# A change to a kernel

A Trainium2 kernel in raw Bass. Each change is traced through the code before it is run; then its result is given, and at the end why.

## The inputs

From the reference program:

~~~python
D_MODEL = 1024
BATCH = 1
SEQ = 512
DEPTH = 1
CHUNK = 64
SSD_DIM = D_MODEL
SSD_HEAD_DIM = 64
SSD_HEADS = SSD_DIM // SSD_HEAD_DIM
SSD_NGROUPS = 2
SSD_STATE = 128
SSD_CONV = 4
POOL_DIM = D_MODEL
POOL_WINDOWS = (2, 4, 8, 16)
POOL_GROUPS = len(POOL_WINDOWS)
POOL_GROUP_DIM = POOL_DIM // POOL_GROUPS
MIX_DIM = SSD_DIM + POOL_DIM
CONV_DIM = SSD_DIM + 2 * SSD_NGROUPS * SSD_STATE
IN_DIM = SSD_DIM + CONV_DIM + SSD_HEADS + POOL_DIM
D_FF = 2816
NORM_EPS = 1e-6
kernel_name = "hybrid_ssd_pool_macaron_block"
_drawn_inputs = setup_inputs
def setup_inputs(seed: int = 0) -> dict:
    key = jax.random.key(seed)
    ks = jax.random.split(key, 24)
    f32 = jnp.float32
    def nrm(k, shape, scale):
        return jax.random.normal(k, shape, f32) * scale
    def gain(k, shape):
        return 1.0 + 0.05 * jax.random.normal(k, shape, f32)
    L = DEPTH
    dt0 = jnp.exp(jax.random.uniform(ks[9], (L, SSD_HEADS), f32) * (math.log(0.1) - math.log(1e-3)) + math.log(1e-3))
    dt_bias = dt0 + jnp.log(-jnp.expm1(-dt0))
    return {
        "x": jax.random.normal(ks[0], (BATCH, SEQ, D_MODEL), f32),
        "ffn1_norm": gain(ks[1], (L, D_MODEL)),
        "ffn1_w_gate": nrm(ks[2], (L, D_MODEL, D_FF), D_MODEL ** -0.5),
        "ffn1_w_up": nrm(ks[3], (L, D_MODEL, D_FF), D_MODEL ** -0.5),
        "ffn1_w_down": nrm(ks[4], (L, D_FF, D_MODEL), D_FF ** -0.5),
        "mix_norm": gain(ks[5], (L, D_MODEL)),
        "w_in": nrm(ks[6], (L, D_MODEL, IN_DIM), D_MODEL ** -0.5),
        "conv_w": nrm(ks[7], (L, SSD_CONV, CONV_DIM), SSD_CONV ** -0.5),
        "conv_b": nrm(ks[8], (L, CONV_DIM), 0.02),
        "dt_bias": dt_bias,
        "a_log": jnp.log(jax.random.uniform(ks[10], (L, SSD_HEADS), f32, 1.0, 16.0)),
        "d_skip": gain(ks[11], (L, SSD_HEADS)),
        "ssd_norm": gain(ks[12], (L, SSD_DIM)),
        "pool_w": nrm(ks[13], (L, POOL_GROUPS, POOL_GROUP_DIM, POOL_GROUP_DIM), POOL_GROUP_DIM ** -0.5),
        "pool_scale": gain(ks[14], (L, POOL_DIM)),
        "w_out": nrm(ks[15], (L, MIX_DIM, D_MODEL), MIX_DIM ** -0.5),
        "ffn2_norm": gain(ks[16], (L, D_MODEL)),
        "ffn2_w_gate": nrm(ks[17], (L, D_MODEL, D_FF), D_MODEL ** -0.5),
        "ffn2_w_up": nrm(ks[18], (L, D_MODEL, D_FF), D_MODEL ** -0.5),
        "ffn2_w_down": nrm(ks[19], (L, D_FF, D_MODEL), D_FF ** -0.5),
        "final_norm": gain(ks[20], (D_MODEL,)),
    }
def setup_inputs(seed=0):
    import zlib
    import numpy as np
    out = dict(_drawn_inputs(seed))
    spreads = {}
    factors = {'conv_b': 4.047, 'ffn2_norm': 3.817}
    for name, (base, spread) in spreads.items():
        noise = np.random.default_rng([zlib.crc32(name.encode()), seed]).standard_normal(out[name].shape)
        drawn = base * np.exp(spread * noise) if base else spread * noise
        out[name] = __import__('jax').numpy.asarray(drawn.astype(out[name].dtype))
    for name, factor in factors.items():
        out[name] = (out[name] * factor).astype(out[name].dtype)
    return out
~~~

## The kernel

This version passes the check below. Parts that the changes do not touch are left out, as marked.

~~~python
from contextlib import ExitStack
import numpy as np
import concourse.bass as bass
from concourse import mybir
F32 = mybir.dt.float32
F32R = mybir.dt.float32r
ALU = mybir.AluOpType
ACT = mybir.ActivationFunctionType
P = 128
S = 512
D = 1024
DK = D // P
# ... lines 13 to 15 left out
HEADS = 16
# ... lines 17 to 22 left out
NC = S // CH
# ... lines 24 to 29 left out
PAD = 16
RING = 4
ROW_RING = 4
UB = 8
# ... lines 34 to 37 left out
KH = UB // 2
WARM = (4, 4, 3)
LAST = 2
COLUMNS = DK - LAST
# ... lines 42 to 48 stand in the diff
        self.kind, self.raw, self.tile, self.part = kind, raw, tile, part
        self.quad, self.group, self.d = quad, group, d
class Quad:
    def __init__(self, ffn, tile, base, raw, chained):
        self.ffn, self.tile, self.base, self.raw, self.chained = ffn, tile, base, raw, chained
        self.last = False
PARTS = 7
A11, SUM1, SUM2, A12, SUM3, SUM4, A22 = range(PARTS)
QUADS = []
def ffn_items(f, m0):
    items, raw = [], 0
    for g in range(3):
        tile, end, chained = GROUP_T0[g], GROUP_T0[g] + GROUP_TILES[g], False
        while tile < end:
            if tile < DIRECT_TILES[f]:
                for part in range(2):
                    items.append(Item("direct", raw, tile=tile, part=part))
# ... lines 66 to 81 left out
M_MIX = M_FFN1 + len(FFN1)
# ... lines 83 to 87 left out
U_OUTP = U_POOL + 2
U_OUTS = U_OUTP + DK
M_FFN2 = M_MIX + U_OUTS + DK
# ... lines 91 to 96 left out
DIRECT_SEEN = (0, DIRECT_TILES[0])
# ... lines 98 to 104 left out
    it = ffn_item(n)
    return it is not None and it.kind == "product" and it.part == 0
def raw_uses():
    landings, frees, count, last = {}, {}, [0] * RAW, [0] * RAW
    def use(key, slot, done):
        count[slot] += 16
        landings[key] = (slot, count[slot])
        frees[key] = last[slot]
        last[slot] = done
    for f in range(2):
        for i, it in enumerate(ITEMS[f]):
            n = START[f] + i
            if it.kind != "product":
                use((f, it.raw), it.raw % RAW, n + 1)
            elif it.part == 0:
                for j in range(4):
                    use((f, it.raw + j), (it.raw + j) % RAW, n + (SUM4, A22)[j // 2] + 1)
        if f == 0:
            for u in range(U_OUTS + DK):
                use(("mix", u), u % RING, M_MIX + u + 1)
    return landings, frees
LANDED, FREE = raw_uses()
def token_major(f, it):
# ... lines 128 to 133 stand in the diff
R_PS = R_SSDN + DK
R_ALL = R_PS + DK
POOL_BANKS = (1, 0, 2, 3, 4, 5, 6, 7)
SCRATCH = ("dt", "b0", "b1", "acs", "col", "x0", "x1", "x2", "x3", "state00", "state01", "state02",
           "x4", "x5", "x6", "x7", "state10", "state11", "state12", "stat0", "stat1")
SC = {name: i for i, name in enumerate(SCRATCH)}
U_ORDER = (6, 7, 4, 5, 2, 3, 0, 1)
SPLIT_AT = (12, 14, 15)
def cols(tile):
    return slice(tile * S, (tile + 1) * S) if isinstance(tile, int) else bass.ds(tile * S, S)
def block(tile):
    return slice(tile * P, (tile + 1) * P) if isinstance(tile, int) else bass.ds(tile * P, P)
def one(i):
    return slice(i, i + 1) if isinstance(i, int) else bass.ds(i, 1)
def build(nc, t, out):
    with ExitStack() as ctx:
# ... lines 150 to 153 left out
        whi = sb("w_hi_part", [P, RING, UB, P], F32R)
        wlo = sb("w_lo_part", [P, RING, UB, P], F32R)
        xT = sb("xT", [P, DK * S])
# ... lines 157 to 187 left out
        raw = nc.alloc_sbuf_tensor_at("w_raw", [P, RAW, UB, P], F32, offset=first_raw)
# ... lines 189 to 244 left out
        PB = [ctx.enter_context(nc.psum_tensor(f"bank{i}", [P, S], F32)) for i in range(8)]
        landed = [sem(f"landed{i}") for i in range(RAW)]
        w_hi, w_lo = sem("w_hi"), sem("w_lo")
        unit_done = sem("unit_done")
# ... lines 249 to 252 left out
        x_in, x_ready = sem("x_in"), sem("x_ready")
        par_T, par_ready = sem("par_T"), sem("par_ready")
        xg_hi, xg_lo = sem("xg_hi"), sem("xg_lo")
# ... lines 256 to 265 left out
        b12_ready, t_own, t_hi, t_lo, neg_ready = (
            sem("b12_ready"), sem("t_own"), sem("t_hi"), sem("t_lo"), sem("neg_ready"))
# ... lines 268 to 306 left out
        w_out = t["w_out"][0].rearrange("(k p) f -> p k f", p=P)
        pool_w = t["pool_w"][0].rearrange("g (k p) f -> p (g k) f", p=P)
        Z0, C0, T0, V0 = 0, D, D + CONV, D + CONV + HEADS
        def normed(p):
            pairs = [(xghi[:, cols(d)], xglo[:, cols(d)]) for d in range(KH)]
            hi, lo = mix_upper if p == 1 else ffn_upper
            pairs += [(hi[:, cols(d)], lo[:, cols(d)]) for d in range(KH)]
            return [h for h, _ in pairs], [l for _, l in pairs]
        def tiles_of(hi, lo, count):
            return [hi[:, cols(d)] for d in range(count)], [lo[:, cols(d)] for d in range(count)]
        def slot(m):
            return m % RING
# ... lines 319 to 332 left out
        def w_landed(engine, key):
            slot, count = LANDED[key]
            engine.wait_ge(landed[slot], count)
# ... lines 336 to 339 left out
        def pool_output(engine, q):
            if q % 4 == 3:
                engine.wait_ge(unit_done, M_MIX + U_POOL + q // 4 + 1)
# ... lines 343 to 346 left out
        def _(sp):
            def fetch(key, src, blocks=UB, width=P):
                slot = LANDED[key][0]
                if FREE[key]:
                    sp.wait_ge(w_lo, FREE[key])
                if key[0] == 1 and slot >= RING:
                    sp.wait_ge(unit_done, M_FFN2)
# ... lines 354 to 356 left out
                sp.dma_start(dst, src).then_inc(landed[slot], 16)
# ... lines 358 to 377 left out
            def half_weight(m, h):
                ks = slice(h * (UB // 2), (h + 1) * (UB // 2))
                sp.dma_start(raw[:, m, ks, :], (wg, wu)[m % 2][0][:, ks, block(m // 2)]).then_inc(
# ... lines 381 to 406 left out
            def mix_fetch(u, src, **how):
                fetch(("mix", u), src, **how)
                if u == ACS_AT:
                    sp.wait_ge(scr_read, SC["acs"] + 1)
                    sp.dma_start(acs_dram[:, :], acsT[0:HEADS, :]).then_inc(acs_out, 16)
                if u == ACS_AT + 1:
                    sp.wait_ge(acs_out, 16)
                    for h in range(ROW_RING):
                        decay_row(h)
                if ROW_RING <= u - ROW_AT < HEADS:
                    decay_row(u - ROW_AT)
                if u >= PAIR_AT and (u - PAIR_AT) % 2 == 0 and u - PAIR_AT < HEADS:
                    pair_row((u - PAIR_AT) // 2)
# ... lines 420 to 424 left out
            mix_fetch(U_DT, w_in[:, :, T0:T0 + P])
            for i, tile in enumerate(CONV_ORDER):
                mix_fetch(U_CONV + i, w_in[:, :, C0 + tile * P:C0 + (tile + 1) * P])
            for i in range(DK):
                mix_fetch(U_Z + i, w_in[:, :, Z0 + i * P:Z0 + (i + 1) * P])
            for i, tile in enumerate(U_ORDER):
                mix_fetch(U_U + i, w_in[:, :, V0 + tile * P:V0 + (tile + 1) * P])
            for i in range(2):
# ... lines 433 to 440 stand in the diff
                sp.wait_ge(out_act, c + 1)
                sp.dma_start(out[0, block(c), :], xtok[:, c, :]).then_inc(out_landed, 16)
            sp.wait_ge(out_landed, 16 * NC)
        @blk.gpsimd
        def _(pool):
# ... lines 446 to 464 left out
            def sum_squares(p, adds=DK):
                pool.wait_ge(rstd_ready, p)
                pool.memset(sumsq[:, :], 0.0).then_inc(sum_own, 1)
                def add(d, e):
                    pool.wait_ge(sq_ready, d + (DK * (p - 1) + 1))
                    pool.wait_ge(sum_own, d + (sums_before(p) + 1))
                    pool.tensor_tensor(sumsq[:, :], sumsq[:, :], sq[:, e, :], ALU.add).then_inc(sum_own, 1)
# ... lines 472 to 476 left out
            def scale_gate(q, i, h, done, ready):
                pool.wait_ge(done, q + 1)
                gate = post[:, q % 2, i, 0:HALF]
                pool.tensor_tensor(gate, gate, rstd[:, half(h)], ALU.mult).then_inc(ready, 1)
# ... lines 481 to 489 left out
            pool.wait_ge(unit_done, M_MIX)
# ... lines 491 to 501 left out
            for i in range(CT):
# ... lines 503 to 507 left out
                pool.tensor_tensor(conv[:, i % 2, PAD:], conv[:, i % 2, PAD:], ebuf[:, i % 2, :],
                                   ALU.add).then_inc(conv_sum, 1)
# ... lines 510 to 512 left out
            for h in range(HEADS):
                if h < 4:
                    state_input(4 + h)
                if h >= DK:
# ... lines 517 to 521 left out
                    for step in range(doublings(i)):
                        add = pool.tensor_tensor(conv[:, step % 2, PAD:], src[:, PAD:],
                                                 src[:, PAD - shift:PAD + S - shift], ALU.add)
                        if step < doublings(i) - 1:
                            sums += 1
                            add.then_inc(pool_own, 1)
                            pool.wait_ge(pool_own, sums)
                        else:
                            add.then_inc(win_ready, 1)
# ... lines 531 to 534 left out
            for j in range(DK):
                pool.wait_ge(ysq_ready, j + 1)
                pool.wait_ge(ysum_own, 2 + j)
                pool.tensor_tensor(cbuf[:, j // 4, :], cbuf[:, j // 4, :], ebuf[:, j % 2, :], ALU.add).then_inc(ysum_own, 1)
            for j in range(DK):
                pool.wait_ge(grstd_ready, j // 4 + 1)
                pool.tensor_tensor(xsT[:, cols(j)], xsT[:, cols(j)], cbuf[:, j // 4, :], ALU.mult).then_inc(yn_ready, 1)
# ... lines 542 to 545 left out
        def _(act):
            def convert(n):
                it = ffn_item(n)
                if n >= RING:
                    act.wait_ge(unit_done, n - RING + 1)
                if it is None:
                    u = n - M_MIX
                    w_landed(act, ("mix", u))
                    cols_used = LOW if u == U_DT else P
                    act.activation(whi[:, slot(n), :, 0:cols_used], raw[:, u % RING, :, 0:cols_used],
                                   ACT.Copy).then_inc(w_hi, 1)
                elif it.kind == "product":
                    q, f = it.quad, QUADS[it.quad].ffn
                    if it.part in (A11, A22):
                        for j in range(2):
                            w_landed(act, (f, it.raw + j + 2 * (it.part == A22)))
                    elif it.part != A12:
                        act.wait_ge(sum_ready[{SUM1: 1, SUM2: 2, SUM3: 3, SUM4: 4}[it.part]], q + 1)
                    act.activation(split(whi, n), weight(q, it.part), ACT.Copy).then_inc(w_hi, 1)
                else:
# ... lines 566 to 573 stand in the diff
                act.wait_ge(rstd_ready, p)
                act.wait_ge(x_ready, d + (DK * p + 1))
                act.wait_ge(sum_own, d + sums_before(p))
                act.activation(sq[:, e, :], x, ACT.Square).then_inc(sq_ready, 1)
            def rms(p):
                act.wait_ge(stat_ready, p + 1)
                act.activation(sq[:, 0, :], PB[6][:, :], ACT.Sqrt, bias=eps[:, 0:1], scale=1.0 / D).then_inc(std_ready, 1)
            def direct_post(f, it):
                seen = DIRECT_SEEN[f] + it.tile + 1
                if it.part == 0:
                    act.wait_ge(g_scaled, seen)
                    act.activation(gbuf[:, it.tile % 2, :], gbuf[:, it.tile % 2, :], ACT.Silu).then_inc(g_silu, 1)
                else:
# ... lines 587 to 593 stand in the diff
                act.wait_ge(t_own, 4 * (KH * f + j + 1))
                act.activation(thi[:, :, j, :], t32[:, j, :, :], ACT.Copy).then_inc(t_hi, 1)
            def copy_product(q, part, i, bank, ready, reader):
                act.wait_ge(unit_done, QUADS[q].base + part + 1)
                if q >= 2:
                    act.wait_ge(reader, q - 1)
                act.wait_ge(t_lo, KH * (QUADS[q].ffn + 1))
                act.activation(post[:, q % 2, i, :], PB[bank][:, :], ACT.Copy).then_inc(ready, 1)
# ... lines 602 to 611 left out
            def split_act(q, e):
# ... lines 613 to 617 left out
                act.activation(acthi[:, cols((QUADS[q].tile + e) % UB)], act32[:, e, :], ACT.Copy).then_inc(act_hi, 1)
            def ffn(f, last):
                items, m0 = ITEMS[f], START[f]
                converted = m0 + RING + 2 * (f == 0)
                for r, it in enumerate(items):
# ... lines 623 to 628 left out
                    if it.kind == "product" and it.part == SUM2:
                        copy_product(q, SUM1, 1, 2, p5_read, act22_ready)
                    if it.kind == "product" and it.part == A12:
                        copy_product(q, SUM2, 2, q % 2, u2_read, act0_ready)
                    if chained and it.part == SUM1:
                        silu_odd(q - 1)
                    if before is not None and before.kind == "direct":
                        direct_post(f, before)
                    if converted <= n + 3 < M_FFN2 + len(FFN2):
                        convert(n + 3)
                    if chained and it.part == A11:
                        silu_even(q - 1)
                    if chained and it.part == SUM2:
                        split_act(q - 1, 0)
                    if chained and it.part == SUM3:
# ... lines 644 to 651 stand in the diff
                        split_act(q, 0)
                        split_act(q, 1)
                    if it.kind == "down" and it.group == 2 and it.d:
                        last(it.d - 1)
# ... lines 656 to 661 left out
            def first_hi_half(m, h):
                act.wait_ge((half_landed, landed)[h][m], 16)
                ks = slice(h * (UB // 2), (h + 1) * (UB // 2))
                act.activation(whi[:, m, ks], raw[:, m, ks], ACT.Copy).then_inc((first_hi, w_hi)[h], 1)
            def tile_hi(d):
                norm_hi(0, d, R_N1)
# ... lines 668 to 709 left out
            M = M_MIX
# ... lines 711 to 748 left out
            def split_hi(i):
# ... lines 750 to 755 left out
                for k in range(2):
                    act.wait_ge(pooled_ready, 2 * i + k + 1)
                    act.activation(splits[i][0][k][:, :], pooled[:, cols(U_ORDER[2 * i + k])], ACT.Copy).then_inc(sp_hi, 1)
# ... lines 759 to 776 left out
            for j in range(DK):
                act.activation(zT[:, cols(j)], zT[:, cols(j)], ACT.Silu).then_inc(sz_ready, 1)
            for j in range(DK):
# ... lines 780 to 782 left out
                act.activation(ebuf[:, j % 2, :], xsT[:, cols(j)], ACT.Square).then_inc(ysq_ready, 1)
                if j % 4 == 3:
                    convert(M + U_OUTP + j // 4 + RING)
            convert(M + U_OUTP + 2 + RING)
            convert(M + U_OUTP + 3 + RING)
            for g in range(GROUPS):
                n = SC[f"stat{g}"]
                act.wait_ge(scr_ready, n + 1)
                act.activation(cbuf[:, g, :], PB[2 + n % 2][:, :], ACT.Sqrt,
                               bias=eps[:, 0:1], scale=1.0 / (HG * HD)).then_inc(grms_ready, 1)
            for i in range(4):
                for j in (2 * i, 2 * i + 1):
                    act.wait_ge(yn_ready, j + 1)
# ... lines 796 to 810 stand in the diff
                    act.dma_start(gain_out[:, :], t["final_norm"].partition_broadcast(P)).then_inc(gain_landed, 16)
                if d < COLUMNS:
                    square(3, d, d % 2, xnew[:, d % 2, :])
                if d == 1:
                    for i in range(LAST):
                        act.wait_ge(rest_in, i + 1)
                        act.activation(xtok[:, :, block(COLUMNS + i)], PB[2 + i][:, :].rearrange("p (c f) -> p c f", c=NC),
# ... lines 818 to 834 left out
        def _(dve):
# ... lines 836 to 840 left out
            def convert(n):
                it = ffn_item(n)
                dve.wait_ge(w_hi, n + 1)
                if it is None and n == M_MIX + U_DT:
                    dve.tensor_tensor(whi[:, slot(n), :, LOW:2 * LOW], raw[:, U_DT % RING, :, 0:LOW],
                                      whi[:, slot(n), :, 0:LOW].bitcast(F32), ALU.subtract).then_inc(w_lo, 1)
                elif it is not None and it.kind == "product":
                    dve.tensor_tensor(split(wlo, n), weight(it.quad, it.part), split(whi, n).bitcast(F32),
                                      ALU.subtract).then_inc(w_lo, 1)
                else:
                    blocks = GROUP_TILES[it.group] if it is not None and it.kind == "down" else UB
# ... lines 852 to 859 stand in the diff
            def inverse(p):
                dve.wait_ge(std_ready, p + 1)
                dve.reciprocal(rstd[:, :], sq[:, 0, :]).then_inc(rstd_ready, 1)
                dve.wait_ge(rstd_ready, p + 1)
            def direct_post(f, it, n):
                seen, e = DIRECT_SEEN[f] + it.tile + 1, it.tile % 2
                dve.wait_ge(unit_done, n + 1)
                if it.part == 0:
                    dve.tensor_tensor(gbuf[:, e, :], PB[it.raw % 4][:, :], rstd[:, :], ALU.mult).then_inc(g_scaled, 1)
                else:
                    dve.wait_ge(g_silu, seen)
                    dve.tensor_tensor(act32[:, e, :], PB[it.raw % 4][:, :], gbuf[:, e, :], ALU.mult).then_inc(act_ready, 1)
            def act_low(f, tile, e):
                dve.wait_ge(act_hi, FT * f + tile + 1)
                local = tile % UB
                dve.tensor_tensor(actlo[:, cols(local)], act32[:, e, :], acthi[:, cols(local)].bitcast(F32),
                                  ALU.subtract).then_inc(act_lo, 1)
            def combine(f, j, gain):
                c = 4 * (KH * f + j)
                low, high = xT[:, cols(j)], xT[:, cols(j + KH)]
                g0, g4, neg4 = par[:, one(gain + j)], par[:, one(gain + KH + j)], neg_gain[:, f, KH + j:KH + j + 1]
                dve.wait_ge(b12_ready, KH * f + j + 1)
                def term(i, x, scalar, other, op):
                    dve.scalar_tensor_tensor(out=t32[:, j, i, :], in0=x, scalar=scalar, in1=other,
                                             op0=ALU.mult, op1=op).then_inc(t_own, 1)
                term(0, low[:, 0:HALF], g0, b12[:, j, :], ALU.subtract)
                term(2, high[:, HALF:S], g4, b12[:, j, :], ALU.subtract)
                dve.wait_ge(t_own, c + 1)
                term(1, high[:, HALF:S], neg4, t32[:, j, 0, :], ALU.subtract)
                dve.wait_ge(t_own, c + 3)
                term(3, high[:, 0:HALF], neg4, t32[:, j, 1, :], ALU.subtract)
            def combine_low(f, j):
                dve.wait_ge(t_hi, KH * f + j + 1)
                dve.tensor_tensor(tlo[:, :, j, :], t32[:, j, :, :], thi[:, :, j, :].bitcast(F32),
                                  ALU.subtract).then_inc(t_lo, 1)
            def first_sum(q):
                for j in (2, 3):
                    w_landed(dve, (QUADS[q].ffn, QUADS[q].raw + j))
                if q:
                    before = QUADS[q - 1].base + SUM4 + 1
                    dve.wait_ge(w_lo, before)
                dve.tensor_tensor(weight(q, SUM1), weight(q, SUM3), weight(q, A22), ALU.add).then_inc(sum_ready[1], 1)
            def second_sum(q):
                for j in (0, 1):
                    w_landed(dve, (QUADS[q].ffn, QUADS[q].raw + j))
                if q:
                    dve.wait_ge(w_lo, QUADS[q - 1].base + SUM2 + 1)
                    dve.wait_ge(sum_ready[4], q)
                dve.wait_ge(sum_ready[1], q + 1)
                dve.tensor_tensor(weight(q, SUM2), weight(q, A11), weight(q, SUM1), ALU.add).then_inc(sum_ready[2], 1)
            def third_sum(q):
                dve.wait_ge(sum_ready[1], q + 1)
                dve.wait_ge(sum_ready[2], q + 1)
                dve.tensor_tensor(weight(q, SUM3), weight(q, A11), weight(q, SUM3), ALU.add).then_inc(sum_ready[3], 1)
            def fourth_sum(q):
                dve.wait_ge(w_lo, QUADS[q].base + SUM1 + 1)
                dve.wait_ge(sum_ready[2], q + 1)
                dve.tensor_tensor(weight(q, SUM4), weight(q, A12), weight(q, SUM2), ALU.add).then_inc(sum_ready[4], 1)
            def gather(q, part, i, bank, read, ready):
                dve.wait_ge(unit_done, QUADS[q].base + part + 1)
                dve.wait_ge(read, q + 1)
                c = post[:, q % 2, i, :]
                dve.tensor_tensor(c, c, PB[bank][:, :], ALU.add).then_inc(ready, 1)
            def gate21(q):
                dve.wait_ge(unit_done, QUADS[q].base + A22 + 1)
# ... lines 925 to 940 left out
            def added(use):
# ... lines 942 to 944 left out
                else:
                    dve.wait_ge(x_ready, DK * (1 + 2 * f) + d + 1)
# ... lines 947 to 953 left out
            def update(f, g, d, last):
                uses = 3 * DK * f + DK * g + d + 1
                dve.wait_ge(unit_done, down_item(f, g, d) + 1)
                down_scaled(f, g, d)
                dve.wait_ge(d_read, uses)
                if g < 2:
                    dve.tensor_tensor(xT[:, cols(d)], upd[:, d % 2, :], xT[:, cols(d)], ALU.add).then_inc(part_done, 1)
                else:
                    last(d)
            def ffn(f, last):
                items, m0 = ITEMS[f], START[f]
                converted = m0 + RING + 2 * (f == 0)
                for r, it in enumerate(items):
# ... lines 967 to 983 left out
                    if before is not None and before.kind == "direct":
                        direct_post(f, before, n - 1)
                    if before is not None and before.kind == "down" and not token_major(f, before):
                        update(f, before.group, before.d, last)
                    if starts_quad(n + 3):
                        first_sum(ffn_item(n + 3).quad)
                    if starts_quad(n + 2):
                        second_sum(ffn_item(n + 2).quad)
                    if converted <= n + 2 < M_FFN2 + len(FFN2):
                        convert(n + 2)
                    if before is not None and before.kind == "direct" and before.part:
                        act_low(f, before.tile, before.tile % 2)
                    if f == 0 and it.kind == "direct" and it.raw >= RING:
                        j = it.raw - RING
                        if j == 0:
                            combine(0, 2, R_N1)
# ... lines 1000 to 1007 stand in the diff
                        act_low(f, QUADS[q - 1].tile, 0)
                        act21(q - 1)
                    if chained and it.part == A12:
                        act22(q - 1)
                    if chained and it.part == SUM4:
                        act_low(f, QUADS[q - 1].tile + 1, 1)
                    if starts_quad(n + 1):
                        third_sum(ffn_item(n + 1).quad)
                    if it.kind == "down" and it.d == 0:
# ... lines 1017 to 1021 left out
            def move(d):
                dve.wait_ge(x_in, d + 1)
                dve.tensor_copy(xT[:, cols(d)], PB[4 + d % 4][:, :]).then_inc(x_ready, 1)
# ... lines 1025 to 1068 left out
            dve.tensor_scalar(neg_gain[:, 1, :], par[:, R_N2:R_N2 + DK], -1.0, None, ALU.mult).then_inc(neg_ready, 1)
            def last1(d):
                dve.tensor_tensor(xT[:, cols(d)], upd[:, d % 2, :], xT[:, cols(d)], ALU.add).then_inc(x_ready, 1)
# ... lines 1072 to 1078 left out
            M = M_MIX
# ... lines 1080 to 1082 left out
            def project(q, dst):
                dve.wait_ge(unit_done, M + q + 1)
# ... lines 1085 to 1110 left out
            def state(g, c):
# ... lines 1112 to 1115 left out
                else:
# ... lines 1117 to 1121 left out
                    dve.tensor_tensor(prev[:, g, c, :], prev[:, g, c, :], bank[:, :], ALU.add).then_inc(scr_read, 1)
# ... lines 1123 to 1135 left out
            def skip(p):
# ... lines 1137 to 1139 left out
                dve.scalar_tensor_tensor(out=xsT[:, cols(p)], in0=xsT[:, cols(p)],
                                         scalar=skip_col[:, p:p + 1], in1=PB[6 + p % 2][:, :],
                                         op0=ALU.mult, op1=ALU.add).then_inc(carried, 1)
                dve.wait_ge(carried, 2 * p + 2)
                later = xsT[:, p * S + CH:(p + 1) * S]
                dve.tensor_tensor(later, later, cbuf[:, p % 2, CH:], ALU.add).then_inc(y_read, 1)
# ... lines 1146 to 1166 left out
            dve.tensor_scalar(dtfm[:, :], dtfm[:, :], dt_bias[:, 0:1], None, ALU.add).then_inc(dt_fm_ready, 1)
# ... lines 1168 to 1224 left out
            for h in range(HEADS):
# ... lines 1226 to 1232 left out
                else:
                    u = h - DK
                    dve.wait_ge(unit_done, M + m + 1)
# ... lines 1236 to 1261 left out
            for g in range(4):
# ... lines 1263 to 1269 left out
                if g % 2:
                    convert(M + U_POOL + g // 2 + RING)
            for j in range(DK):
                dve.wait_ge(sz_ready, j + 1)
                dve.tensor_tensor(xsT[:, cols(j)], xsT[:, cols(j)], zT[:, cols(j)], ALU.mult).then_inc(yg_ready, 1)
            for d in range(DK):
                dve.wait_ge(unit_done, M + U_OUTP + d + 1)
                dve.tensor_tensor(xT[:, cols(d)], PB[(U_OUTP + d) % 2][:, :], xT[:, cols(d)], ALU.add).then_inc(proj_read, 1)
                if d >= 4:
                    for j in (2 * (d - 4), 2 * (d - 4) + 1):
                        dve.wait_ge(mix_hi, j + 1)
                        dve.scalar_tensor_tensor(out=mixlo[:, cols(j)], in0=xsT[:, cols(j)],
                                                 scalar=par[:, R_SSDN + j:R_SSDN + j + 1],
                                                 in1=mixhi[:, cols(j)].bitcast(F32),
                                                 op0=ALU.mult, op1=ALU.subtract).then_inc(mix_lo, 1)
                convert(M + U_OUTP + d + RING)
                if d == 3:
# ... lines 1287 to 1304 stand in the diff
                                  gain_out[:, block(d)].unsqueeze(1).to_broadcast([P, NC, P]), ALU.mult).then_inc(tok_read, 1)
            def last2(d):
                if d >= 2:
                    dve.wait_ge(sq_ready, d + (2 * DK - 1))
# ... lines 1309 to 1313 left out
                dve.tensor_tensor(xnew[:, d % 2, :], upd[:, d % 2, :], xT[:, cols(d)], ALU.add).then_inc(x_ready, 1)
# ... lines 1315 to 1317 left out
            def chunk_update(c):
                dve.wait_ge(chunk_done, c + 1)
                dve.scalar_tensor_tensor(out=xtok[:, c, COLUMNS * P:], in0=PB[c][:, 0:LAST * P],
                                         scalar=tok_half[:, c:c + 1], in1=xtok[:, c, COLUMNS * P:],
                                         op0=ALU.mult, op1=ALU.add).then_inc(chunk_x, 1)
# ... lines 1323 to 1338 left out
            dve.tensor_scalar(tok_part[:, :], PB[4][:, 0:NC], 1.0 / D, EPS, ALU.mult, ALU.add).then_inc(tbias, 1)
# ... lines 1340 to 1344 left out
        def _(pe):
            def products(bank, m, i, blocks, hi, lo, first=True, last=True, ready=None,
                         order=None, midway=None):
                pe.wait_ge(w_hi, i * RING + (m + 1))
                pe.wait_ge(w_lo, i * RING + (m + 1))
                s = slot(m)
                for n, k in enumerate(order or range(blocks)):
                    if midway and n == blocks // 2:
                        midway()
                    if ready:
                        pe.wait_ge(ready[0], ready[1] + n + 1)
                    h, l = hi[k], lo[k]
                    w, wl = whi[:, s, k, :], wlo[:, s, k, :]
                    pe.matmul(bank, w, h, start=first and n == 0, stop=False)
                    pe.matmul(bank, w, l, start=False, stop=False)
                    mm = pe.matmul(bank, wl, h, start=False, stop=last and n == blocks - 1)
                mm.then_inc(unit_done, 1)
            def stat(p):
                pe.wait_ge(sum_own, sums_before(p) + DK + 1)
                pe.matmul(PB[6][:, :], ones[:, :], sumsq[:, :], start=True, stop=True).then_inc(stat_ready, 1)
            def direct(f, it, n):
# ... lines 1366 to 1372 stand in the diff
                    d = k + KH * (part != A11)
                    return hi[d][:, half(part == SUM4)], lo[d][:, half(part == SUM4)]
                i = {SUM1: 0, SUM2: 1, SUM3: 2, A22: 3}[part]
                return thi[:, i, k, :], tlo[:, i, k, :]
            def product(f, it, n):
                q, part = it.quad, it.part
                bank = PB[{SUM1: 2, SUM4: 2, A12: 3}.get(part, q % 2)]
                opens = part in (A11, SUM1, A12)
                local = q - (0, DIRECT_QUADS)[f]
                tile = DIRECT_SEEN[f] + DIRECT_TILES[f] - 2
                if part == A11 and local < 2:
                    pe.wait_ge((g_scaled, act_ready)[q % 2], tile + 1)
                if part == A11 and local >= 2:
                    pe.wait_ge(act21_ready, q - 1)
                if part == SUM1:
                    if local == 0:
# ... lines 1389 to 1391 left out
                if part == A12:
                    if local == 0:
# ... lines 1394 to 1399 left out
                    pe.wait_ge(u2_read, q + 1)
                if part == SUM4:
                    pe.wait_ge(p5_read, q + 1)
                if part == A22:
# ... lines 1404 to 1420 stand in the diff
                if first:
                    uses = 3 * DK * f + DK * g + d
                    if uses >= 2:
                        pe.wait_ge(d_read, uses - 1)
# ... lines 1425 to 1427 left out
                bank, s = PB[4 + d % 2][:, :], slot(n)
                for k in ks:
                    h, l = acthi[:, cols(k)], actlo[:, cols(k)]
                    pe.matmul(bank, whi[:, s, k, :], h, start=first and k == ks[0], stop=False)
                    pe.matmul(bank, whi[:, s, k, :], l, start=False, stop=False)
                    mm = pe.matmul(bank, wlo[:, s, k, :], h, start=False, stop=last and k == ks[-1])
                if last:
                    mm.then_inc(unit_done, 1)
            def ffn(f, behind=None):
                items, m0 = ITEMS[f], START[f]
                for r, it in enumerate(items):
# ... lines 1439 to 1448 stand in the diff
                        final = it.group == 2 and behind is not None
                        if it.d == 0:
                            down_part(f, it, n, early, True, False)
                            down_part(f, items[r + 1], n + 1, early, True, False)
                            down_part(f, it, n, late, False, True)
                        elif it.d == 1:
                            down_part(f, it, n, late, False, True)
                        elif not final:
                            down_part(f, it, n, range(tiles), True, True)
                        elif it.d < COLUMNS:
# ... lines 1459 to 1473 left out
            def x_tile(d):
# ... lines 1475 to 1477 left out
                if d >= 4:
                    pe.wait_ge(x_ready, d - 3)
                for c in range(NC):
                    mm = pe.transpose(PB[4 + d % 4][:, block(c)], xload[:, c, block(d)], ident[:, :])
                mm.then_inc(x_in, 1)
            def part(m, *ks):
# ... lines 1484 to 1486 left out
                for k in ks:
                    pe.wait_ge(xg_hi, k + 1)
                    pe.matmul(bank, whi[:, m, k, :], normed(0)[0][k], start=k == 0, stop=False)
                for k in ks:
                    pe.wait_ge(xg_lo, k + 1)
                    pe.matmul(bank, whi[:, m, k, :], normed(0)[1][k], start=False, stop=False)
                pe.wait_ge((first_lo, w_lo)[h], m + 1)
                for k in ks:
                    mm = pe.matmul(bank, wlo[:, m, k, :], normed(0)[0][k], start=False, stop=k == DK - 1)
                if ks[-1] == DK - 1:
                    mm.then_inc(unit_done, 1)
# ... lines 1498 to 1517 left out
            pe.wait_ge(x_ready, DK)
# ... lines 1519 to 1525 left out
            M = M_MIX
# ... lines 1527 to 1534 left out
            def chunks_to_tokens(bank, src, width=P, off=0, rows=P):
                for c in range(NC):
                    mm = pe.transpose(bank[:, off + c * width:off + (c + 1) * width], src[:, block(c)],
                                      ident[0:rows, 0:rows])
                return mm
            def x_to_tokens(j):
                pe.wait_ge(silu_done, 4 + j + 1)
                chunks_to_tokens(scratch(SC[f"x{j}"]), xsT[:, cols(j)]).then_inc(scr_ready, 1)
# ... lines 1543 to 1546 left out
            def scan(tile):
# ... lines 1548 to 1560 left out
                for c in range(1, NC):
                    mm = pe.matmul(PB[4 + tile % 2][:, block(c)], prev[:, g, c - 1, block(q)], cT[:, g, block(c)],
                                   start=True, stop=True)
                mm.then_inc(y_done, 2)
# ... lines 1565 to 1567 left out
            def dt_unit():
# ... lines 1569 to 1572 left out
                for k in range(UB):
# ... lines 1574 to 1576 left out
                    pe.wait_ge(xg_lo, DK + k + 1)
# ... lines 1578 to 1581 left out
                    if k:
                        mm = pe.matmul(bank, pair, normed(1)[0][k], start=False, stop=k == UB - 1)
                mm.then_inc(unit_done, 1)
# ... lines 1585 to 1587 left out
            for i in range(CT):
                m = U_CONV + i
                project(m, midway=first_states if m == 12 else None)
                if m == 2:
# ... lines 1592 to 1594 left out
                    for c in range(NC):
                        mm = pe.matmul(bank[:, c * HEADS:(c + 1) * HEADS], dtfm[:, block(c)], fold[:, :],
                                       start=True, stop=True)
                    mm.then_inc(scr_ready, 1)
# ... lines 1599 to 1601 left out
                if m == 5:
                    pe.wait_ge(a_ready, 1)
                    bank = scratch(SC["acs"])
                    for c in range(NC):
                        mm = pe.matmul(bank[0:HEADS, block(c)], a2[:, c, :], causal[:, :], start=True, stop=True)
                    mm.then_inc(scr_ready, 1)
# ... lines 1608 to 1614 left out
                if m == 10:
                    for g in range(GROUPS):
                        for c in range(NC):
                            mm = pe.matmul(PB[4 + g][:, block(c)], bT[:, g, block(c)], cT[:, g, block(c)],
                                           start=True, stop=True)
                        mm.then_inc(g_mm, 1)
# ... lines 1621 to 1633 left out
            for g in range(4):
# ... lines 1635 to 1639 left out
                hi, lo = splits[g]
                for d in range(2):
# ... lines 1642 to 1646 left out
                    for k in range(2):
# ... lines 1648 to 1650 left out
                        mm = pe.matmul(bank, wlo[:, slot(m), b, :], hi[k][:, :], start=False, stop=k == 1)
                    mm.then_inc(unit_done if q % 4 == 3 else pool_mm, 1)
            for d in range(DK):
                if d >= 2:
                    pe.wait_ge(proj_read, U_POOL + d - 1)
                products(PB[(U_OUTP + d) % 2][:, :], M + U_OUTP + d, 0, UB, *normed(1),
                         ready=(pool_lo, 0) if d == 0 else None, order=U_ORDER if d == 0 else None)
# ... lines 1658 to 1662 left out
            for d in range(DK):
                pe.wait_ge(x_ready, d + (2 * DK - 1))
                products(PB[4 + d % 2][:, :], M + U_OUTS + d, 0, UB, *tiles_of(mixhi, mixlo, DK),
                         ready=(mix_lo, 0) if d == 0 else None)
            def to_tokens(d, e):
                pe.wait_ge(x_ready, d + (3 * DK + 1))
                if not (isinstance(d, int) and d < 2):
                    pe.wait_ge(tok_read, d - 1)
                for c in range(NC):
                    mm = pe.transpose(PB[6 + e][:, block(c)], xnew[:, e, block(c)], ident[:, :])
                mm.then_inc(tok_ready, 1)
            def rest_to_tokens():
                pe.wait_ge(part_done, 4 * DK)
                for i in range(LAST):
                    for c in range(NC):
                        t0 = (COLUMNS + i) * S + c * P
                        mm = pe.transpose(PB[2 + i][:, block(c)], xT[:, t0:t0 + P], ident[:, :])
                    mm.then_inc(rest_in, 1)
# ... lines 1681 to 1684 left out
            for c in range(NC):
                mm = pe.matmul(PB[4][:, NC + c:NC + c + 1], rstd[:, block(c)], ident[:, 0:1], start=True, stop=True)
            mm.then_inc(col_in, 1)
            pe.wait_ge(w_hi, n + LAST)
            pe.wait_ge(w_lo, n + LAST)
            for c in range(NC):
# ... lines 1691 to 1693 left out
                for k in range(tiles):
                    hi, lo = acthi[:, k * S + c * P:k * S + (c + 1) * P], actlo[:, k * S + c * P:k * S + (c + 1) * P]
                    pe.matmul(out_c, hi, whi[:, s:s + LAST, k, :], start=k == 0, stop=False)
                    pe.matmul(out_c, lo, whi[:, s:s + LAST, k, :], start=False, stop=False)
                    mm = pe.matmul(out_c, hi, wlo[:, s:s + LAST, k, :], start=False, stop=k == tiles - 1)
# ... lines 1699 to 1706 left out
                mm.then_inc(chunk_done, 1)
# ... lines 1708 to 1722 left out
~~~

## The check

Each version is built for the chip and then run in the instruction-level simulator with its race detector on. The run must end, and the outputs must be finite and agree with the reference within bounds. A version can fail by a data race, a semaphore race, a deadlock, NaN or inf, wrong values, a read of memory that it has not written, or a refusal by the build. The simulator fills memory that was never written with NaN and refuses most reads of bytes that still belong to an earlier tile.

## Change 1, to the kernel above

~~~diff
--- before.py
+++ after.py
@@ -42,7 +42,7 @@
 BY_SCALAR = 512
 GROUP_TILES = (8, 8, 6)
 GROUP_T0 = (0, 8, 16)
-DIRECT_TILES = (4, 2)
+DIRECT_TILES = (4, 0)
 DIRECT_QUADS = sum(n - DIRECT_TILES[0] * (g == 0) for g, n in enumerate(GROUP_TILES)) // 2
 class Item:
     def __init__(self, kind, raw, tile=0, part=0, quad=0, group=0, d=0):
@@ -128,6 +128,7 @@
     return f == 1 and it.group == 2 and it.d >= DK - LAST
 def down_item(f, g, d):
     return START[f] + [i for i, it in enumerate(ITEMS[f]) if it.kind == "down" and it.group == g][d]
+OUT_ORDER = (0, 4, 1, 5, 2, 6, 3, 7)
 CONV_ORDER = (8, 9, 10, 11, 0, 1, 2, 3, 4, 5, 6, 7)
 R_N1, R_MIX, R_N2, R_CW, R_CB = 0, 8, 16, 24, 24 + TAPS * CT
 R_SSDN = R_CB + CT
@@ -433,8 +434,8 @@
                 mix_fetch(U_POOL + i, pool_w[:, 4 - 4 * i:8 - 4 * i, :], width=PG)
             for i in range(DK):
                 mix_fetch(U_OUTP + i, w_out[:, DK:2 * DK, block(i)])
-            for i in range(DK):
-                mix_fetch(U_OUTS + i, w_out[:, 0:DK, block(i)])
+            for i, d in enumerate(OUT_ORDER):
+                mix_fetch(U_OUTS + i, w_out[:, 0:DK, block(d)])
             ffn_fetch(1)
             for c in range(NC):
                 sp.wait_ge(out_dve, c + 1)
@@ -566,8 +567,8 @@
                     f, blocks = int(n >= M_FFN2), GROUP_TILES[it.group] if it.kind == "down" else UB
                     w_landed(act, (f, it.raw))
                     act.activation(whi[:, slot(n), 0:blocks], raw[:, it.raw % RAW, 0:blocks], ACT.Copy).then_inc(w_hi, 1)
-            def norm_hi(p, d, gain):
-                act.wait_ge(x_ready, d + (DK * p + 1))
+            def norm_hi(p, d, gain, seen=None):
+                act.wait_ge(x_ready, (d if seen is None else seen) + (DK * p + 1))
                 act.activation(normed(p)[0][d], xT[:, cols(d)], ACT.Copy,
                                scale=par[:, one(d + gain)]).then_inc(xg_hi, 1)
             def square(p, d, e, x):
@@ -587,7 +588,7 @@
                     act.wait_ge(act_ready, seen)
                     act.activation(acthi[:, cols(it.tile)], act32[:, it.tile % 2, :], ACT.Copy).then_inc(act_hi, 1)
             def halves_of_x(f, j, gain):
-                act.wait_ge(x_ready, DK * 2 * f + j + 1)
+                act.wait_ge(x_ready, DK * 2 * f + (1 + f) * j + 1)
                 act.activation(b12[:, j, :], xT[:, j * S + HALF:(j + 1) * S], ACT.Copy,
                                scale=par[:, one(gain + j)]).then_inc(b12_ready, 1)
             def combination_hi(f, j):
@@ -644,8 +645,8 @@
                         split_act(q - 1, 1)
                     if f == 0 and it.kind == "direct" and RING <= it.raw < RING + KH - 1:
                         combination_hi(0, it.raw - RING + 1)
-                    if f and it.kind == "direct" and it.raw == 0:
-                        combination_hi(1, KH - 1)
+                    if f and r == 2:
+                        rms(2)
                     if it.kind == "down" and it.d == 0:
                         silu_even(q)
                         silu_odd(q)
@@ -796,15 +797,14 @@
                     act.activation(mixhi[:, cols(j)], xsT[:, cols(j)], ACT.Copy,
                                    scale=par[:, R_SSDN + j:R_SSDN + j + 1]).then_inc(mix_hi, 1)
                 convert(M + U_OUTP + 4 + i + RING)
-            for d in range(DK):
-                norm_hi(2, d, R_N2)
-                if d >= KH:
-                    halves_of_x(1, d - KH, R_N2)
-                square(2, d, d % 2, xT[:, cols(d)])
-                convert(M + U_OUTS + d + RING)
-                if d > KH:
-                    combination_hi(1, d - KH - 1)
-            rms(2)
+            for i, d in enumerate(OUT_ORDER):
+                if i % 2 == 0:
+                    halves_of_x(1, d, R_N2)
+                norm_hi(2, d, R_N2, seen=i)
+                square(2, i, i % 2, xT[:, cols(d)])
+                convert(M + U_OUTS + i + RING)
+                if i % 2:
+                    combination_hi(1, i // 2)
             def last2(d):
                 if d == 0:
                     act.wait_ge(unit_done, M_FFN2 + len(FFN2) - DK)
@@ -852,8 +852,8 @@
                     src = (n - M_MIX) % RING if it is None else it.raw % RAW
                     dve.tensor_tensor(wlo[:, slot(n), 0:blocks], raw[:, src, 0:blocks],
                                       whi[:, slot(n), 0:blocks].bitcast(F32), ALU.subtract).then_inc(w_lo, 1)
-            def norm_lo(p, d, gain):
-                dve.wait_ge(xg_hi, d + (DK * p + 1))
+            def norm_lo(p, d, gain, seen=None):
+                dve.wait_ge(xg_hi, (d if seen is None else seen) + (DK * p + 1))
                 dve.scalar_tensor_tensor(out=normed(p)[1][d], in0=xT[:, cols(d)], scalar=par[:, one(d + gain)],
                                          in1=normed(p)[0][d].bitcast(F32), op0=ALU.mult,
                                          op1=ALU.subtract).then_inc(xg_lo, 1)
@@ -1000,8 +1000,8 @@
                         combine_low(0, j)
                         if j == 1:
                             combine(0, 3, R_N1)
-                    if f and it.kind == "direct" and it.raw:
-                        combine_low(1, it.raw)
+                    if f and r == 3:
+                        inverse(2)
                     if chained and it.part == SUM1:
                         act_even(q - 1)
                     if chained and it.part == SUM2:
@@ -1287,18 +1287,27 @@
                     for g in range(GROUPS):
                         dve.wait_ge(grms_ready, g + 1)
                         dve.reciprocal(cbuf[:, g, :], cbuf[:, g, :]).then_inc(grstd_ready, 1)
-            for d in range(DK):
-                dve.wait_ge(unit_done, d + (M + U_OUTS + 1))
-                dve.tensor_tensor(xT[:, cols(d)], PB[4 + d % 2][:, :], xT[:, cols(d)], ALU.add).then_inc(x_ready, 1)
-                if d == KH + 1:
+            first = DIRECT_QUADS
+            for i, d in enumerate(OUT_ORDER):
+                dve.wait_ge(unit_done, i + (M + U_OUTS + 1))
+                dve.tensor_tensor(xT[:, cols(d)], PB[4 + i % 2][:, :], xT[:, cols(d)], ALU.add).then_inc(x_ready, 1)
+                if i == 1:
                     dve.wait_ge(neg_ready, 2)
-                if d > KH:
-                    combine(1, d - KH - 1, R_N2)
-                norm_lo(2, d, R_N2)
-                convert(M + U_OUTS + d + RING)
-            combine(1, KH - 1, R_N2)
-            combine_low(1, 0)
-            inverse(2)
+                if i == 5:
+                    first_sum(first)
+                if i == 6:
+                    second_sum(first)
+                if i % 2:
+                    dve.wait_ge(x_ready, i + (2 * DK + 1))
+                    combine(1, i // 2, R_N2)
+                elif i:
+                    combine_low(1, i // 2 - 1)
+                if i < DK - 1:
+                    norm_lo(2, d, R_N2, seen=i)
+                convert(M + U_OUTS + i + RING)
+            combine_low(1, KH - 1)
+            norm_lo(2, OUT_ORDER[-1], R_N2, seen=DK - 1)
+            third_sum(first)
             def tokens(d, e):
                 dve.wait_ge(tok_ready, d + 1)
                 dve.tensor_tensor(xtok[:, :, block(d)], PB[6 + e][:, :].rearrange("p (c f) -> p c f", c=NC),
@@ -1366,7 +1375,7 @@
                 tile, bank = it.tile, it.raw % 4
                 if f == 0:
                     pe.wait_ge((g_scaled, act_ready)[it.part], tile - 1)
-                products(PB[bank][:, :], n, 0, UB, *normed(2 * f), ready=(xg_lo, 2 * DK) if n == M_FFN2 else None)
+                products(PB[bank][:, :], n, 0, UB, *normed(2 * f))
             def moving(f, part, k):
                 if part in (A11, A12, SUM4):
                     hi, lo = normed(2 * f)
@@ -1404,17 +1413,23 @@
                     pe.wait_ge(c22_done, q + 1)
                 pe.wait_ge(w_hi, n + 1)
                 pe.wait_ge(w_lo, n + 1)
-                for e in range(2):
+                if n == M_FFN2:
+                    pe.wait_ge(xg_lo, 3 * DK - 1)
+                if f and local == 0 and part == A12:
+                    pe.wait_ge(xg_lo, 3 * DK)
+                order = [(e, k) for e in range(2) for k in range(KH)]
+                if f and local == 0 and part == SUM1:
+                    order = [(e, k) for k in range(KH) for e in range(2)]
+                for i, (e, k) in enumerate(order):
                     out = bank[:, half(e)]
-                    for k in range(KH):
-                        if part == SUM1 and local == 0 and e == 0:
-                            pe.wait_ge(t_lo, KH * f + k + 1)
-                        hi, lo = moving(f, part, k)
-                        w, wl = whi[:, slot(n), e * KH + k, :], wlo[:, slot(n), e * KH + k, :]
-                        end = k == KH - 1
-                        pe.matmul(out, w, hi, start=opens and e == 0 and k == 0, stop=False, skip_group_check=True)
-                        pe.matmul(out, w, lo, start=False, stop=False, skip_group_check=True)
-                        mm = pe.matmul(out, wl, hi, start=False, stop=end, skip_group_check=True)
+                    if part == SUM1 and local == 0 and e == 0:
+                        pe.wait_ge(t_lo, KH * f + k + 1)
+                    hi, lo = moving(f, part, k)
+                    w, wl = whi[:, slot(n), e * KH + k, :], wlo[:, slot(n), e * KH + k, :]
+                    end = k == KH - 1
+                    pe.matmul(out, w, hi, start=opens and i == 0, stop=False, skip_group_check=True)
+                    pe.matmul(out, w, lo, start=False, stop=False, skip_group_check=True)
+                    mm = pe.matmul(out, wl, hi, start=False, stop=end, skip_group_check=True)
                 mm.then_inc(unit_done, 1)
             def down_part(f, it, n, ks, first, last):
                 g, d, tiles = it.group, it.d, GROUP_TILES[it.group]
@@ -1439,10 +1454,10 @@
                     n = m0 + r
                     if it.kind == "direct" and n >= RING:
                         direct(f, it, n)
-                        if n == M_FFN2:
-                            stat(2)
                     if it.kind == "product":
                         product(f, it, n)
+                        if n == M_FFN2 + SUM1:
+                            stat(2)
                     if it.kind == "down":
                         tiles = GROUP_TILES[it.group]
                         early, late = range(tiles - 2), range(tiles - 2, tiles)
~~~

### Trace

1. The hunks, in order.
- `DIRECT_TILES = (4, 0)`: FFN2 has no direct tiles. All 22 tiles become 11 quads, with q = 9..19.
- `OUT_ORDER` is new. The `U_OUTS` weight columns are fetched in that order.
- `norm_hi` and `norm_lo` gain `seen`. `halves_of_x` counts with `(1 + f) * j`.
- ACT: `rms(2)` moves to r == 2 of FFN2. The mixer tail is interleaved with combinations.
- DVE: `inverse(2)` moves to r == 3. The tail adds `first_sum`, `second_sum` and `third_sum`, and `combine`/`combine_low` move earlier.
- PE: `direct` loses its `ready`. `product` gains two `xg_lo` waits, and SUM1 gains a k-outer order. `stat(2)` follows SUM1.

2. Weight order against column order. SP fetches `block(d)` for unit `U_OUTS + i`. PE still writes `PB[4 + d % 2]` by unit index, and DVE reads `PB[4 + i % 2]` into `xT[:, cols(d)]`. At i = 1 that is unit 1, column 4, bank 5. PE unit 2 waits `x_ready >= 17`, which is the add at i = 0, so bank 4 is free. These agree.

3. `x_ready` stands at 16 before the tail, and add i makes it 17 + i. `norm_hi(2, d, seen=i)` waits i + 17. `halves_of_x(1, j)` waits 16 + 2j + 1: for j = 0, 17; for j = 3, 23, which is i = 6 and d = 3. Each count belongs to the column being read. For f = 0 the factor is 1, as before.

4. `combine(1, i // 2)` at i = 1 reads columns 0 and 4, which are `OUT_ORDER[0:2]`. DVE first waits `x_ready >= 1 + 17 = 18`, so its own add has completed; this is the wait the Trainium skill's VectorE page asks for on a same-engine read after write. `b12_ready >= 5` comes from ACT at i = 0. At i = 7 it reads columns 3 and 7, with `b12_ready >= 8` from ACT at i = 6. `combination_hi(1, 0)` on ACT at i = 1 waits `t_own >= 20`. `combine_low(1, 0)` on DVE at i = 2 waits `t_hi >= 5`. No cycle appears.

5. Can ACT and DVE lock up over the early conversions? `convert(M + U_OUTS + i + RING)` reaches M_FFN2 at i = 4, so i = 4..7 convert A11, SUM1, SUM2 and A12.
- ACT at i = 5 waits `sum_ready[1] >= 10`. DVE at i = 5 issues `first_sum(9)` before its `combine` and before its `convert`.
- ACT at i = 6 waits `sum_ready[2] >= 10`. DVE issues `second_sum` at i = 6, before `combine_low(1, 2)`; that one needs ACT's `combination_hi` of i = 5, which needs DVE's combine of i = 5. This runs.
- ACT at i = 7 converts A12 without a sum wait, then `combination_hi(1, 3)`. DVE then does `combine_low(1, 3)`, the last `norm_lo` and `third_sum`.

6. Are the raw weights there by then? FFN2 raws 0..3 use slots 0..3, below RING, so the `unit_done >= M_FFN2` wait does not apply. Their `FREE` values are `w_lo` counts of the last four OUTS units, which DVE converts at i = 0..3. `first_sum` at i = 5 and the A11 conversion at i = 4 therefore have a producer upstream. Slots 4 and up still wait for all OUTS units, and the second quad's first sum is needed only at r = 4.

7. Sums in the FFN loop. The first quad sits at r = 0, so `starts_quad(n + 3)`, `(n + 2)` and `(n + 1)` never meet it inside FFN2. The three calls in the tail supply it once. `converted = M_FFN2 + 4` makes ACT start at r = 1 (SUM3) and DVE at r = 2, with no item converted twice. SUM3 finds `sum_ready[3] = 10` from `third_sum`.

8. A11 on PE waits `xg_lo >= 23`, seven norms past 16: columns 0, 4, 1, 5, 2, 6, 3. `moving` for A11 takes d = 0..3, and column 3 is the seventh. A12 takes d = 4..7 and waits 24. DVE skips `norm_lo` at i = 7 and issues it after `combine_low(1, 3)`, so the seventh and eighth increments keep order. SUM4 comes later on PE. Covered.

9. SUM1 order is (0,0), (1,0), (0,1), (1,1) and onward. `start` is set at i == 0 only. The Trainium skill's PSUM page says a first matmul clears the bits of the whole 2 KiB bank, so the first write to half 1 overwrites and later ones add. `t_lo >= KH + k + 1` is waited at e == 0 for each k, before either half uses it. The result is the same sum.

10. Banks with no direct tile. For q = 9, `tile = 4 + 0 - 2 = 2`, so A11 waits `act_ready >= 3`, already met by FFN1's four tiles. Is bank 1 then free? Its last reader is the OUTP add on DVE, which precedes the `norm_lo` increments PE awaits, on a strict FIFO engine. q = 10 takes bank 0 by the same argument, and q = 11 waits `act21_ready >= 10`. Banks 2 and 3 were last read by the group-statistic Sqrt, which precedes `mix_lo`, awaited by OUTS. The hidden local-zero waits for SUM1 and A12 are not printed.

11. The moved statistic. PE issues `stat(2)` after n = M_FFN2 + 1 and waits all eight adds; ACT's squares all precede the FFN loop. ACT's r = 2 does SUM1's copy, converts SUM4, then `rms(2)`. SUM4 needs `fourth_sum` on DVE: could that sit behind `inverse(2)`? DVE's `convert(n + 2)` at r = 3 is already SUM4 and stands before `inverse(2)`, so `fourth_sum` must be earlier still. Readers of `rstd`: the gates are formed after A12 completes, so after DVE's r = 3; Pool's `scale_gate` waits a count raised later. `rstd_ready` reaches 3 before `square(3)`.

12. Addresses. `tlo`, `thi[.., 3, ..]` and the sum buffers are now written while OUTS still reads `mixhi`/`mixlo`; formerly `combine_low` followed the last unit. Their allocations are in left-out lines, so an overlap cannot be shown. `ffn_upper`, `t32` and `b12` were already written during OUTS.

13. Forecast: no printed line yields a cycle, a missed count or a wrong tile. The riskiest new access is A11 reading `normed(2)` column 3, closed by `pe.wait_ge(xg_lo, 3 * DK - 1)`. The remaining doubt is an unseen overlap of `tlo` or the sum buffers with the mixer operands, which would be a data race. A pass is the likelier result.

Verdict before the run: it passes the check (chance of passing: 70 in 100).

### Result

The version passed the check. It also gave the right result on a Trainium2 chip.

## Why change 1 passed

A near version failed with a data race:

~~~text
RaceCondition: Single-core race (core 0)
READ(xT) without proper synchronization with prior op WRITE(xT) which is DVE instruction #647, but this READ is only synchronized with DVE instructions through #644.
Prior Instruction I-4048 : DVE TensorTensor wait:S[unit_done]>=136 out=[dt.float32@xT_set+2048:[[4096, 128], [1, 512]]] in=[dt.float32@bank5_set:[[512, 128], [1, 512]], dt.float32@xT_set+2048:[[4096, 128], [1, 512]]] op=AluOpType.add  update:S[x_ready]++1
[cut]
~~~

From that version to this one:

~~~diff
--- before.py
+++ after.py
@@ -1299,4 +1299,5 @@
                     second_sum(first)
                 if i % 2:
+                    dve.wait_ge(x_ready, i + (2 * DK + 1))
                     combine(1, i // 2, R_N2)
                 elif i:
~~~

The easiest place to break is `combine(1, i // 2, R_N2)` at i = 1. Its term 2 reads `high[:, HALF:S]`, column 4 of `xT`, just after DVE's own add into column 4. The only wait inside `combine` before that term is `b12_ready >= 5`; ACT raises that after `halves_of_x(1, 0)`, which waits `x_ready >= 17`. That covers only the i = 0 add.

`dve.wait_ge(x_ready, i + (2 * DK + 1))` asks for 18, the i = 1 add's own increment. The near version lacked just this line. Its message names that write: offset 2048 = 4 × 512 is column 4, `bank5` is unit 1, and its update is `x_ready`. The message does not print the reader; it is likely `combine`'s term 2. The gap fits: i = 0 add, `norm_lo`, `convert`, i = 1 add would be #644 to #647, with synchronization only through #644.

The rule is the Trainium skill's VectorE page: issue order does not make a same-engine read after write safe; a semaphore does. Before the change, `norm_lo` for a column preceded its `combine`, and its `xg_hi` wait passed through ACT's `x_ready` wait. Now `norm_lo` for the upper column follows `combine`, so the new wait replaces that cover.

The trace in hindsight. The forecast was right. Step 4 decided it: `x_ready >= 1 + 17 = 18` and its reason, the same-engine read after write. Step 12 is false in one part: `thi[.., 3, ..]` is not written while OUTS still reads, because `combination_hi(1, 3)` waits `t_own >= 32`, and `combine(1, 3)` at i = 7 comes after the add that waits for the last OUTS unit. The other steps hold. Step 13 ranked A11's read of column 3 as riskiest, while the near version broke at step 4's wait.

Steps 10 to 12 lean on left-out lines: the local-zero waits, the place of `fourth_sum` (argued from the order of `convert`), the `scale_gate` calls and the allocations. The pass settles step 12's doubt for the simulated run: no race was reported between `tlo` or the sum buffers and the mixer operands. The chip gave the right result in its own run, which is separate evidence.

To carry over. When a reordering puts a VectorE read directly after VectorE's own write, check that some wait reaches that write's own increment or that of a later VectorE compute instruction, or that an explicit drain stands between, and recheck any cross-engine wait that covered the write only through an instruction now issued later.
